# A change to a kernel

A Trainium2 kernel in raw Bass. Each change is traced through the code before it is run; then its result is given, and at the end why.

## The inputs

From the reference program:

~~~python
D_MODEL = 1024
BATCH = 1
SEQ = 256
DEPTH = 2
CHUNK = 64
Q_BLOCK = 128
HEAD_DIM = 64
MEM_LEN = 256
MEM_HEADS = 4
MEM_W = MEM_HEADS * HEAD_DIM
MIX_W = D_MODEL
BR_W = MIX_W - MEM_W
A_HEADS = BR_W // HEAD_DIM
B_HEADS = BR_W // (2 * HEAD_DIM)
LORA_W = 64
LORA_A = 64
N_A = DEPTH // 2
N_B = DEPTH - N_A
A_SHIFT = 3 * BR_W + LORA_W + LORA_A
A_IN = A_SHIFT + BR_W + 2 * MEM_W
B_IN = 2 * BR_W + 2 * MEM_W
NORM_EPS = 1e-6
LNX_EPS = 64e-5
DEPTH_2 = 1
N_META = 16
D_FF = 2816
RET_HEADS = 4
RET_DK = 256
RET_DV = 512
RET_CHUNK = 128
ATT_HEADS = 8
ATT_DH = 128
IDX_HEADS = 8
IDX_DH = 64
TOPK_MAX = 256
DSA_QBLOCK = 32
ROPE_THETA = 10000.0
EPS = 1e-6
RET_QK = RET_HEADS * RET_DK
RET_V = RET_HEADS * RET_DV
ATT_W = ATT_HEADS * ATT_DH
IDX_Q = IDX_HEADS * IDX_DH
IN_SPLITS = (RET_QK, RET_QK, RET_V, RET_V, ATT_W, ATT_W, ATT_W, IDX_Q, IDX_DH, IDX_HEADS, D_MODEL, D_MODEL)
D_IN = sum(IN_SPLITS)
_drawn_inputs = setup_inputs
def setup_inputs(seed=0):
    out = dict(first_inputs(seed))
    for name, value in second_inputs(seed + 1).items():
        if name != "x":
            out[name + "_2"] = value
    return out
def setup_inputs(seed=0):
    import zlib
    import numpy as np
    out = dict(_drawn_inputs(seed))
    spreads = {}
    factors = {'mem_norm': 7.294,
     'b_lam_q1': 2.758,
     'b_lam_k1': 4.443,
     'ffn1_norm_2': 8.0,
     'mix_norm_2': 5.692,
     'ffn2_norm_2': 21.468,
     'final_norm_2': 8.295}
    for name, (base, spread) in spreads.items():
        noise = np.random.default_rng([zlib.crc32(name.encode()), seed]).standard_normal(out[name].shape)
        drawn = base * np.exp(spread * noise) if base else spread * noise
        out[name] = __import__('jax').numpy.asarray(drawn.astype(out[name].dtype))
    for name, factor in factors.items():
        out[name] = (out[name] * factor).astype(out[name].dtype)
    return out
~~~

## The kernel

This version passes the check below. Parts that the changes do not touch are left out, as marked.

~~~python
import math
from contextlib import ExitStack
import numpy as np
import concourse.bass as bass
from concourse import mybir
P = 128
D = 1024
KT = D // P
S = 256
N_META = 16
T = S + N_META
MEM = 256
# ... lines 13 to 20 left out
RET_HEADS, RET_DV = 4, 512
# ... lines 22 to 44 left out
ALU = mybir.AluOpType
ACT = mybir.ActivationFunctionType
AX_X = mybir.AxisListType.X
N_RAW, N_SPLIT = 4, 3
SUMMED = {"x0": 8, "mo0": 6, "mo1": 6, "mix": 7, "ffn2": 6, "final": 7}
# ... lines 50 to 56 stand in the diff
LAYER0_LATE = [25, 26, 27, 28] + list(range(19, 25))
LAYER1_BETWEEN = [pair for h in range(1, BT) for pair in (("b_w_in", h), ("w_kv", h), ("w_kv", BT + h - 1))
                  if pair not in (("b_w_in", 1), ("b_w_in", 2))] \
    + [("w_kv", 2 * BT - 1)] + [("b_w_in", p) for p in list(range(12, 16)) + list(range(6, 12))]
def weight_order():
# ... lines 62 to 69 left out
    order += [("idx", p, KT) for p in [5, 4] + list(range(4))] + [("ret", p, KT) for p in range(16)]
    order += [("rv", p, KT) for p in range(16)] + [("rg", p, KT) for p in range(16)]
# ... lines 72 to 89 left out
TABLES_B = [("rcos", T), ("rsin", T), ("acos", T), ("asin", T), ("icos", T), ("isin", T), ("decay", RET_HEADS * KW),
# ... lines 91 to 111 left out
def const_tables():
# ... lines 113 to 130 left out
    dec = np.zeros((P, RET_HEADS, KW))
    for h in range(RET_HEADS):
# ... lines 133 to 149 left out
    def up(self, key):
        self.n += 1
        self.at[key] = self.n
        return self.sem, 1
    def past(self, key):
        return self.sem, self.at.get(key, 0) if Signal.counting else self.at[key]
# ... lines 156 to 158 left out
    def up(self, key):
        return self.whole.up((self.name, key))
    def past(self, key):
        return self.whole.past((self.name, key))
# ... lines 163 to 165 left out
    def wait_ge(self, sem, value):
        if self.met.get(sem, 0) < value:
            self.met[sem] = value
            self.engine.wait_ge(sem, value)
# ... lines 170 to 177 left out
    def take(self):
        return self.free.pop(0)
    def give(self, i, *events):
        self.free.append((i, events))
# ... lines 182 to 200 left out
def build(nc, xT, memT, metaT, vecs, tab_a, tab_r, tab_b, lora, w, outT):
    with ExitStack() as ctx:
        signals = []
        def sem(name):
            return ctx.enter_context(nc.semaphore(name))
        def signal(name):
            signals.append(Signal(sem(name)))
            return signals[-1]
        def steps_of(name, *names):
            whole = signal(name)
            return [Step(whole, n) for n in names]
        def sb(name, shape, scope=ctx, dt=F32):
            return scope.enter_context(nc.sbuf_tensor(name, shape, dt))
# ... lines 214 to 296 left out
        tmp2 = [sb(f"tmp2{i}", [P, T]) for i in range(7)]
# ... lines 298 to 313 left out
        rv = sb("rv", [P, 3, RET_HEADS * RET_DV])
# ... lines 315 to 338 left out
        by_chunk = lambda buf, i: buf[:, i, :].rearrange("p (c t) -> p c t", c=2)
        b4 = lambda a: a.unsqueeze(1).broadcast_to([P, 4, P])
        v4 = lambda a: a.rearrange("p (g n) -> p g n", g=4)
# ... lines 342 to 346 left out
        pair = lambda buf, j: buf[:, 2 * j:2 * j + 2, :]
        flat2 = lambda a: a.rearrange("p a b -> p (a b)")
        zdst = lambda panel: zl[:, :] if panel == 18 else (zr, zk, zv)[panel // BT][:, panel % BT, :]
        lanes_flat, blocks_flat = sqr_flat[:, 0:BLK * BLK], sqr_flat[:, BLK * BLK:2 * BLK * BLK]
        lanes = lanes_flat.rearrange("p (r c) -> p r c", r=BLK)
        blocks = blocks_flat.rearrange("p (m c) -> p m c", m=BLK)
        lanes_tmp, lanes_diag = zl[:, :], lanes_flat[:, 0:BLK * BLK:BLK + 1]
        col_first = lambda a: a.rearrange("p a c -> p c a")
        wu_w, wu_u = wu[:, 0:2, :], wu[:, 2:4, :]
        x_diag = wu[:, :, :].rearrange("p a b -> p (a b)")[:, 0:BLK * BLK].rearrange("p (m c) -> p m c", m=BLK)
# ... lines 357 to 360 left out
        quad = [slice(r * BLK, (r + 1) * BLK) for r in range(P // BLK)]
        low, high = slice(0, HD), slice(HD, P)
        def nlt_of(g):
            return work_flat[:, g * 512:(g + 1) * 512]
        def pieces(g):
            p, j = GROUPS[g]
            for q in range(4):
                yield q, 2 * j + q // 2, HD * p, (q % 2) * CH
# ... lines 369 to 385 left out
        in_hi, in_lo = signal("input_hi"), signal("input_lo")
# ... lines 387 to 389 left out
        th, lr_w, lr_sig, cum, lr_a, agate = (signal(n) for n in (
            "tanh", "lora_w", "lora_sig", "decay_sum", "lora_a", "a_gate"))
        inv_e, ed_e = signal("decay_inv"), signal("decay_exp")
        k_sq = signal("key_sq")
        k_norm, bt, ah = steps_of("keys_by_vector", "norm", "b_tilde", "a_hat")
# ... lines 395 to 402 stand in the diff
        vt_mm, vt_d, bk_mm, bk_d = (signal(n) for n in ("v_turn", "v_tok", "bk_turn", "bk_tok"))
        bon_mm, bon = signal("bonus_mm"), signal("bonus")
        mat_mm, mat_d, wmm, wd, umm, ud, ymm, yd, st_mm, st_d = (signal(n) for n in (
            "mat_mm", "mat", "w_mm", "w", "u_mm", "u", "y_mm", "y", "state_mm", "state"))
        ws_mm, wsd = signal("w_of_state_mm"), signal("w_of_state")
        ms, mtr, mo = steps_of("mem_att_by_tensor", "s", "turn", "o")
        mexp, mpt = steps_of("mem_att_by_scalar", "exp", "pt")
        mmax, mneg, mrec, mprob, ym = steps_of("mem_att_by_vector", "max", "neg", "rec", "prob", "y")
        qm_d, sg, gated = signal("q_mem"), signal("sigmoid"), signal("silu")
        gn_d, gn_sq = signal("gn_centred"), signal("gn_sq")
        gn_g, gn_w, gn = steps_of("gn_by_vector", "gain", "scaled", "y")
# ... lines 414 to 418 left out
        d_b, d_max, d_neg, d_rec, d_lam, d_mul, d_p, d_r = steps_of(
            "dif_by_vector", "bias", "max", "neg", "rec", "lam", "mul", "p", "r")
        d_s, d_tr, d_o = steps_of("dif_by_tensor", "s", "turn", "o")
        d_exp, d_pt, d_sq = steps_of("dif_by_scalar", "exp", "pt", "sq")
# ... lines 423 to 428 left out
        tk_m, tk_r, mk_a, mk_b, mk = steps_of("topk", "max", "out", "gt", "add", "mask")
# ... lines 430 to 432 left out
        rg_a, rg_s, rg_m, rg_x = (signal(n) for n in ("rg_in", "rg_sig", "rg_mul", "rg_out"))
        g2_m, g2 = signal("gate2_in"), signal("gate2")
        mg_r, mg_a, mg = signal("merge_ret"), signal("merge_att"), signal("merged")
        at_s, at_tr, at_o = steps_of("att_by_tensor", "s", "turn", "o")
        at_e, at_pt = steps_of("att_by_scalar", "exp", "pt")
        at_m, at_max, at_neg, at_rec, at_p = steps_of("att_by_vector", "masked", "max", "neg", "rec", "p")
        fin, fin_c = signal("final"), signal("final_scaled")
        fin_p = signal("final_by_pool")
        SRC = {
            "mem0": (lambda k: mh[:, k, :], lambda k: ml[:, k, :], in_lo, "mem0"),
            "mem1": (lambda k: mh1[:, k, :], lambda k: ml1[:, k, :], in_lo, "mem1"),
            "h0": (lambda k: xh[:, k, 0:S], lambda k: xl[:, k, 0:S], in_lo, "h0"),
            "y0": (lambda k: xh[:, k, 0:S], lambda k: xl[:, k, 0:S], in_lo, "y0"),
            "pre1": (lambda k: xh[:, k, 0:S], lambda k: xl[:, k, 0:S], in_lo, "pre1"),
            "kvn": (lambda k: kh[:, k, :], lambda k: kl[:, k, :], in_lo, "kvn"),
            "y1": (lambda k: xh[:, k, 0:S], lambda k: xl[:, k, 0:S], in_lo, "y1"),
            "ffn1": (lambda k: xh[:, k, :], lambda k: xl[:, k, :], in_lo, "ffn1"),
            "hid1": (lambda k: hid[1][0][:, k, :], lambda k: hid[1][1][:, k, :], f_lo, 1),
            "mix": (lambda k: xh[:, k, :], lambda k: xl[:, k, :], in_lo, "mix"),
            "mixq": (lambda k: xh[:, k, QS], lambda k: xl[:, k, QS], in_lo, "mix"),
            "yg": (lambda k: yh[:, k, :], lambda k: yl[:, k, :], in_lo, "yg"),
            "ya": (lambda k: xh[:, k, 0:S], lambda k: xl[:, k, 0:S], in_lo, "ya"),
            "mg": (lambda k: yh[:, k, :], lambda k: yl[:, k, :], in_lo, "mg"),
            "ffn2": (lambda k: xh[:, k, 0:S], lambda k: xl[:, k, 0:S], in_lo, "ffn2"),
            "hid2": (lambda k: hid[2][0][:, k, :], lambda k: hid[2][1][:, k, :], f_lo, 2),
        }
        def schedule():
            steps = []
            do = lambda *step: steps.append(step)
# ... lines 462 to 466 left out
            last_chunk = {}
# ... lines 468 to 471 left out
            def split_hi():
                n = len(n_hi)
                if n < len(STREAM):
                    buf, freed = split_ring.take()
                    n_hi.append(buf)
                    do("w_hi", n, buf, freed)
            def split_lo():
                n = len(ready)
                if n < len(STREAM):
                    do("w_lo", n, n_hi[n])
                    ready.append(n_hi[n])
                    load_next()
            def weights(name, panel, k0):
                n = n_used[0]
                assert STREAM[n][0:3] == (name, panel, k0), (STREAM[n], name, panel, k0)
                n_used[0] += 1
                lag = 1 if depth[0] > N_SPLIT else 0
                while len(ready) < min(n + depth[0] - lag, len(STREAM)):
                    while len(n_hi) < min(len(ready) + 1 + lag, n + depth[0], len(STREAM)) and split_ring.free:
# ... lines 491 to 500 stand in the diff
                        split_hi()
                    split_lo()
            def more_splits(base, n, *events):
                extra.extend(range(base, base + n))
                depth[0] += n
# ... lines 506 to 512 left out
            def give_split(buf, n):
                if buf in extra and depth[0] == N_SPLIT:
                    extra.remove(buf)
                else:
                    split_ring.give(buf, (used, n))
            late, kept, between, second = [], [], [], []
            def settle(last=True):
                flush_second()
                while late:
                    evac, panel, b, n = late.pop(0)
                    freed_by = evac(panel, b, n)
                    if freed_by is None:
                        kept.append(b)
                    else:
                        bank.give(b, *freed_by)
                if last:
                    flush_second()
            def flush_second():
                while second:
                    do(*second.pop(0))
            def project(name, panels, src, n_tok, evac, kt=KT, hook=None, keep=False):
                for panel in panels:
                    b, freed = bank.take()
                    for k0, nk in chunks_of(kt):
                        n, buf = weights(name, panel, k0)
                        do("mm", n, buf, b, freed if k0 == 0 else (), src, kt, n_tok)
                        give_split(buf, n)
                    last_chunk[name, panel] = n
                    if hook is not None:
                        hook()
                        hook = None
                    settle(last=False)
                    late.append((evac, panel, b, n))
                if not keep:
                    settle()
            def begin(items, part=range(KT)):
                group, given = [], []
                for name, panel, src, n_tok, evac in items:
                    b, freed = bank.take()
                    n, buf = weights(name, panel, 0)
                    last_chunk[name, panel] = n
                    group.append((n, buf, b, freed, src, n_tok))
                    given.append((evac, panel, b, n))
                do("mm_group", group, part, True, len(part) == KT)
                return group, given, len(part) == KT, [k for k in range(KT) if k not in part]
            def finish(begun):
# ... lines 559 to 561 left out
                for n, buf, *_ in group:
                    give_split(buf, n)
                settle(last=False)
                late.extend(given)
            def fill(n=1):
                for _ in range(n):
                    if between:
                        item = between.pop(0)
# ... lines 570 to 574 left out
                        project(name, [panel], src, n_tok, evac, keep=True)
            def need(name, panel):
                while (name, panel) in between:
                    fill()
                settle()
# ... lines 580 to 586 left out
            def token_major(fam, n_tok):
                pending = []
                def flush():
                    panel, t = pending.pop(0)
# ... lines 591 to 594 left out
                def evac(panel, b, n):
# ... lines 596 to 599 left out
                    pending.append((panel, t))
# ... lines 601 to 731 left out
            def keys(i):
# ... lines 733 to 746 left out
                if i % 2:
# ... lines 748 to 751 left out
                    waiting.append(two)
            def triangles():
                if waiting:
                    two = waiting.pop(0)
# ... lines 756 to 1005 left out
            def ffn(n):
# ... lines 1007 to 1033 left out
                def down_evac(panel, b, m):
                    do("residual", f"ffn{n}", panel, b, m)
                    second.append(("next_split", f"ffn{n}", panel, last_chunk[f"ffn{n}_up", FT - 1]))
                    if n == 2:
                        second.append(("final_scale", panel))
# ... lines 1039 to 1041 left out
                for panel in range(KT):
                    if panel == KT - 3:
                        fewer_splits()
                    project(f"ffn{n}_down", [panel], f"hid{n}", FFN_TOK[n], down_evac, kt=FT, keep=True)
                settle()
                assert not extra
                do("phase", f"ffn{n}", last_chunk[f"ffn{n}_down", KT - 1])
            assert not extra
            ffn(1)
            def idx_evac(panel, b, m):
# ... lines 1052 to 1060 left out
                held_iw.append(t)
# ... lines 1062 to 1071 left out
            finish(begin([("idx", 5, "mixq", S, idx_evac), ("idx", 4, "mix", T, idx_evac)]))
            mix_stat()
            project("idx", [0, 1], "mixq", S, idx_evac, keep=True)
            project("idx", [2, 3], "mixq", S, idx_evac, hook=turn_weights)
# ... lines 1076 to 1083 left out
            def choose():
                if choosing:
                    do("choose", *choosing.pop(0))
# ... lines 1087 to 1100 left out
            for which, p0, src, n_tok in (("q", 0, "mixq", S), ("k", 8, "mix", T)):
                for h in range(RET_HEADS):
                    project("ret", [p0 + 2 * h], src, n_tok, hold)
                    project("ret", [p0 + 2 * h + 1], src, n_tok, ret_rope(which))
                    bank.give(kept.pop(), *held["give"])
                    choose()
            rv_evac, flush = token_major("rv", T)
            for panel in range(16):
                project("rv", [panel], "mix", T, rv_evac, keep=True)
                choose()
            settle()
            flush()
            yr_ring, pr_ring = Ring(2), Ring(2)
            def ret_head(h):
# ... lines 1115 to 1118 left out
                yield
                yb, f_y = yr_ring.take()
                outs = []
                for e in range(4):
                    b, freed = bank.take()
                    t, f_t = tmp.take()
                    do("ret_o", h, e, pb, b, freed, t, f_t, yb, f_y)
                    bank.give(b, (rt_sq, (h, e)), (rt_c, (h, e)))
                    outs.append(t)
                pr_ring.give(pb, (rt_o, (h, 3)))
                yield
                def norm():
                    r, f_r = tmp.take()
                    b, freed = bank.take()
                    do("ret_n", h, outs, yb, r, f_r, b, freed)
                    bank.give(b, (rs_ln, f"ret{h}"))
                    for t in outs:
                        tmp.give(t, (rs_sum, f"ret{h}"))
                    tmp.give(r, (rt_y, (h, 3)))
                def rg_evac(panel, b, m):
# ... lines 1139 to 1153 stand in the diff
                a, f_a = tmp.take()
                s, f_s_ = tmp.take()
                do("rope", "aqk", panel, b, m, a, f_a, s, f_s_, None)
                tmp.give(a, (rp, ("aqk", panel)))
                tmp.give(s, (rp, ("aqk", panel)))
                return ((rp_b, ("aqk", panel)),)
            project("aqk", list(range(8)), "mixq", S, aqk_evac, keep=True)
            project("aqk", list(range(8, 16)), "mix", T, aqk_evac)
            av_evac, flush = token_major("av", T)
            project("av", list(range(8)), "mix", T, av_evac)
# ... lines 1164 to 1167 left out
            project("g2", list(range(16)), "mixq", S, gate2_evac)
# ... lines 1169 to 1172 left out
            def att_head(h):
# ... lines 1174 to 1179 left out
                yield
# ... lines 1181 to 1187 left out
                yield
                b, freed = bank.take()
                do("att_o", h, pt, b, freed, last_chunk["g2", 15])
                pr_ring.give(pt, (at_o, h))
                bank.give(b, (in_lo, ("ya", h)))
                yield
            heads, live = [att_head(h) for h in range(ATT_HEADS)], []
            for step in range(ATT_HEADS + 3):
                if step < ATT_HEADS:
                    live.append(heads[step])
                for g in list(live):
# ... lines 1199 to 1202 left out
                if step < KT:
                    project("ret_out", [step], "yg", S, ret_out_evac, kt=16)
            def att_out_evac(panel, b, m):
                do("att_out", panel, b, m)
                second.append(("merged_split", panel, last_chunk["ret_out", KT - 1]))
                return ((mg_a, panel),)
            project("att_out", list(range(KT)), "ya", S, att_out_evac)
            def mix_evac(panel, b, m):
                do("residual", "mix", panel, b, m)
                second.append(("next_split", "mix", panel, last_chunk["att_out", KT - 1]))
# ... lines 1213 to 1215 left out
            project("mix_out", list(range(2, KT)), "mg", S, mix_evac)
            do("phase", "mix", last_chunk["mix_out", KT - 1])
# ... lines 1218 to 1250 left out
        tmp_of = lambda fam: tmp2 if fam in ("rv", "av") else tmp1
# ... lines 1252 to 1289 left out
        def gpsimd_program(g):
            on = Lane(g)
            for kind, *a in steps:
                if kind == "mem_sq":
                    on.wait_ge(*in_lo.past(("h0", KT - 1)))
# ... lines 1295 to 1314 left out
                elif kind == "zero":
                    on.wait_ge(*in_lo.past(("h0", KT - 1)))
                    g.memset(blocks[:, 24:BLK, :], 0.0).then_inc(*blk_zero.up(0))
# ... lines 1318 to 1351 left out
                elif kind == "silu1":
                    which, i, t, f_t = a
                    buf = gm1 if which == "gm" else gate1
                    on.wait_ge(*sg.past(("1" + which, i)))
                    g.tensor_tensor(buf[:, i, :], buf[:, i, :], tmp1[t][:, :], ALU.mult).then_inc(
# ... lines 1357 to 1364 left out
                elif kind == "rope":
# ... lines 1366 to 1368 left out
                    g.tensor_tensor(ROPE[fam][2](panel), tmp2[t][:, 0:n_tok], tmp2[s][:, 0:n_tok], ALU.add).then_inc(
# ... lines 1370 to 1379 left out
        def scalar_program(s):
# ... lines 1381 to 1397 left out
            for kind, *a in steps:
                if kind == "w_hi":
                    n, buf, freed = a
# ... lines 1401 to 1403 left out
                    s.activation(splits[buf][0][:, 0:nk * P], raws[n % N_RAW][:, 0:nk * P], ACT.Copy).then_inc(
# ... lines 1405 to 1488 left out
                    which, i, b, n, t, freed = a
                    on.wait_ge(*used.past(n))
                    after(on, freed)
                    sigmoid(tmp1[t][:, :], banks[b][:, 0:S], ("0" + which, i))
                elif kind == "qm":
# ... lines 1494 to 1500 stand in the diff
                        o = slice(r * BLK, (r + 1) * BLK)
                        last = s.activation(blocks[o, 4 * g:4 * g + 4, :], v4(nlt_of(g))[o, :, o], ACT.Copy)
                    last.then_inc(*blk_d.up(g))
                elif kind == "lanes_out":
                    on.wait_ge(*xt_zero.past(0))
                    on.wait_ge(*ln_out.past("x"))
# ... lines 1507 to 1509 left out
                elif kind == "scatter":
                    on.wait_ge(*ln_out.past("t"))
                    for r in (2, 3):
                        last = s.activation(xt_m[quad[r], :, quad[r]], blocks[quad[r], 0:24, :], ACT.Copy)
                    last.then_inc(*xts.up("high"))
                    for r in (0, 1):
                        last = s.activation(xt_m[quad[r], :, quad[r]], blocks[quad[r], 0:24, :], ACT.Copy)
# ... lines 1517 to 1521 left out
                elif kind == "lev_xt":
                    n, b, freed = a
                    m = slice(8 * n, 8 * n + 8)
                    on.wait_ge(*t_mm.past((n, 5)))
                    for r in (0, 2):
                        last = s.activation(xt_m[quad[r], m, quad[r + 1]], by_eight(b)[quad[r], :, 0:BLK], ACT.Copy)
# ... lines 1528 to 1626 left out
                elif kind == "phase" and a[0] in (0, 1):
                    on.wait_ge(*in_lo.past((MO[a[0]][3], KT - 1)))
# ... lines 1629 to 1632 left out
                elif kind == "kv_split":
                    for k in range(KT):
                        on.wait_ge(*in_lo.past(("pre1", k)))
# ... lines 1636 to 1666 left out
                elif kind == "silu1":
                    which, i, t, f_t = a
                    buf = gm1 if which == "gm" else gate1
# ... lines 1670 to 1672 left out
                elif kind == "ffn_gate":
# ... lines 1674 to 1678 left out
                    s.activation(tmp2[g][:, c], tmp2[t][:, c], ACT.Sigmoid).then_inc(*f_s.up((n, panel)))
                elif kind == "ffn_up":
                    n, panel, b, m, t, g, u, f_u_ = a
                    on.wait_ge(*f_x.past((n, panel)))
                    s.activation(hid[n][0][:, panel, :], tmp2[t][:, 0:FFN_TOK[n]], ACT.Copy).then_inc(
# ... lines 1684 to 1707 left out
                elif kind == "ret_o":
                    h, e, pb, b, freed, t, f_t, yb, f_y = a
                    on.wait_ge(*rt_o.past((h, e)))
                    after(on, f_t)
                    s.activation(tmp2[t][:, 0:S], banks[b][:, 0:S], ACT.Square).then_inc(*rt_sq.up((h, e)))
                elif kind == "ret_n":
                    h, outs, yb, r, f_r, b, freed = a
                    after(on, f_r)
                    rsqrt(f"ret{h}", tmp2[r][:, 0:S], banks[b][:, 0:S])
                elif kind == "rg":
                    panel, b, m, t, f_t, g, f_g_, yb = a
                    tables(ACT.Sigmoid)
                    on.wait_ge(*rg_a.past(panel))
                    after(on, f_g_)
                    s.activation(tmp2[g][:, 0:S], tmp2[t][:, 0:S], ACT.Sigmoid).then_inc(*rg_s.up(panel))
                elif kind == "rg_split":
                    panel, t, g, yb = a
                    on.wait_ge(*rg_x.past(panel))
                    s.activation(yh[:, panel, :], tmp2[t][:, 0:S], ACT.Copy, scale=1.0).then_inc(
# ... lines 1727 to 1759 left out
        def vector_program(v):
# ... lines 1761 to 1767 left out
            for kind, *a in steps:
                if kind == "w_lo":
                    n, buf = a
                    c = slice(0, STREAM[n][3] * P)
                    hi, lo = splits[buf]
# ... lines 1773 to 1783 left out
                elif kind == "mem_split":
                    layer, = a
                    hi, lo = (mh1, ml1) if layer else (mh, ml)
                    for k in range(KT):
                        on.wait_ge(*in_hi.past((f"mem{layer}", k)))
                        v.scalar_tensor_tensor(lo[:, k, :], (mem_in1 if layer else mem_in)[:, k, :],
                                               col(f"memn{layer}", k),
                                               hi[:, k, :].bitcast(F32), ALU.mult, ALU.subtract).then_inc(
                            *in_lo.up((f"mem{layer}", k)))
# ... lines 1793 to 1817 left out
                elif kind == "x_split":
                    on.wait_ge(*rs.past("x0"))
                    for j in range(KT // 2 + 1):
                        if j < KT // 2:
                            two = slice(2 * j, 2 * j + 2)
# ... lines 1823 to 1825 left out
                        for k in (2 * j - 2, 2 * j - 1) if j else ():
                            on.wait_ge(*in_hi.past(("h0", k)))
                            v.scalar_tensor_tensor(xl[:, k, 0:S], sq_x[:, k, :], col("pre0", k),
                                                   xh[:, k, 0:S].bitcast(F32), ALU.mult, ALU.subtract).then_inc(
                                *in_lo.up(("h0", k)))
# ... lines 1831 to 1865 left out
                elif kind == "tri_0":
                    g, b = a
                    on.wait_ge(*in_hi.past(("mem0", KT - 1)))
                    on.wait_ge(*rs_sum.past("mem"))
                    on.wait_ge(in_tr, 16)
# ... lines 1871 to 1883 stand in the diff
                    on.wait_ge(*(ln.past(s - 1) if s > 1 else ln_in.past(0)))
                    prod = lanes_tmp[:, 0:s * n].rearrange("p (r c) -> p r c", r=s)
                    v.tensor_tensor(prod, lanes[:, 0:s, s:s + 1].broadcast_to([P, s, n]),
                                    lanes[:, s:s + 1, s + 1:BLK].broadcast_to([P, s, n]), ALU.mult).then_inc(
                        *ln_m.up(s))
                    on.wait_ge(*ln_m.past(s))
                    v.tensor_tensor(lanes[:, 0:s, s + 1:BLK], lanes[:, 0:s, s + 1:BLK], prod, ALU.add).then_inc(
                        *ln.up(s))
# ... lines 1892 to 1898 stand in the diff
                    on.wait_ge(*lr_sig.past(BT - 1))
                    v.memset(lanes_diag, 1.0).then_inc(*ln_in.up(0))
                elif kind == "lanes_out":
                    on.wait_ge(*ln.past(BLK - 2))
                    on.wait_ge(*used.past(STREAM.index(("w_mem0", 3, 0, KT))))
                    v.transpose(col_first(x_diag), lanes).then_inc(*ln_out.up("x"))
                    v.transpose(col_first(blocks), col_first(lanes)).then_inc(*ln_out.up("t"))
                elif kind == "lev_y":
                    n, level, b, freed = a
                    m = slice(8 * n, 8 * n + 8)
                    on.wait_ge(*xt_zero.past(0))
                    on.wait_ge(*y_mm.past((n, level)))
                    if level == 5:
                        for r in (1, 3):
                            last = v.tensor_copy(yy_m[quad[r], m, 0:BLK], by_eight(b)[quad[r], :, 0:BLK])
                    else:
                        last = v.tensor_copy(yy_m[high, m, :], by_eight(b)[high, :, :])
                    last.then_inc(*yy_d.up((n, level)))
                elif kind == "lev_xt":
                    n, b, freed = a
                    on.wait_ge(*x_mm.past(n))
                    v.tensor_copy(xx_m[quad[1], 8 * n:8 * n + 8, 0:BLK], by_eight(b)[quad[1], :, 0:BLK]).then_inc(
                        *xx_d.up(n))
# ... lines 1922 to 1998 left out
                elif kind == "branch0":
# ... lines 2000 to 2003 left out
                    v.tensor_tensor(xl[:, c, 0:S], qm0[:, :, :] if j == 3 else pair(ysb, j),
                                    xh[:, c, 0:S].bitcast(F32), ALU.subtract).then_inc(*in_lo.up(("y0", j)))
                elif kind == "branch":
# ... lines 2007 to 2011 left out
                    for k in ([i - 1] if 0 < i < BT - 1 else [i - 1, i] if i == BT - 1 else [i] if i else []):
                        on.wait_ge(*used.past(LAST_PRE1))
                        on.wait_ge(*in_hi.past(("y1", k)))
                        v.tensor_tensor(xl[:, k, 0:S], rh1[:, k, :] if k < BT else qm1[:, k - BT, :],
                                        xh[:, k, 0:S].bitcast(F32), ALU.subtract).then_inc(*in_lo.up(("y1", k)))
# ... lines 2017 to 2050 left out
                elif kind == "kv_split":
                    for k in range(KT):
                        on.wait_ge(*in_hi.past(("kvn", k)))
                        v.scalar_tensor_tensor(kl[:, k, :], x1(k), col("kvn", k), kh[:, k, :].bitcast(F32), ALU.mult,
                                               ALU.subtract).then_inc(*in_lo.up(("kvn", k)))
# ... lines 2056 to 2103 left out
                elif kind == "ffn_gate":
                    n, panel, b, m, t, f_t, g, f_g_ = a
                    times_rms(tmp2[t][:, 0:FFN_TOK[n]], b, m, f"ffn{n}", FFN_TOK[n], f_t).then_inc(*f_g.up((n, panel)))
                elif kind == "ffn_up":
# ... lines 2108 to 2110 left out
                    times_rms(tmp2[u][:, c], b, m, f"ffn{n}", FFN_TOK[n], f_u_).then_inc(*f_u.up((n, panel)))
                    on.wait_ge(*f_s.past((n, panel)))
                    v.tensor_tensor(gate, gate, tmp2[g][:, c], ALU.mult).then_inc(*f_gs.up((n, panel)))
                    on.wait_ge(*f_gs.past((n, panel)))
                    v.tensor_tensor(gate, gate, tmp2[u][:, c], ALU.mult).then_inc(*f_x.up((n, panel)))
# ... lines 2116 to 2139 left out
                elif kind == "rope":
# ... lines 2141 to 2146 left out
                    c = slice(0, n_tok)
                    v.tensor_tensor(tmp2[t][:, c], banks[b][:, c], cos, ALU.mult).then_inc(*rp_a.up((fam, panel)))
                    after(on, f_s_)
                    v.tensor_tensor(tmp2[s_][0:64, c], banks[b][64:128, c], sin[0:64, :], ALU.mult)
                    v.tensor_tensor(tmp2[s_][64:128, c], banks[b][0:64, c], sin[64:128, :], ALU.mult).then_inc(
# ... lines 2152 to 2159 left out
                elif kind == "idx_w":
                    b, m, t, f_t = a
                    times_rms(tmp2[t][:, 0:S], b, m, "mix", S, f_t).then_inc(*iw_t.up(0))
# ... lines 2163 to 2174 left out
                elif kind == "score":
# ... lines 2176 to 2180 left out
                    for j, (q0, n, wd_) in enumerate(QT):
                        c = slice(QO[j], QO[j] + wd_)
# ... lines 2183 to 2186 left out
                elif kind == "choose":
                    j, i = a
                    q0, n, wd_ = QT[j]
                    c = slice(QO[j], QO[j] + wd_)
# ... lines 2191 to 2205 left out
                elif kind == "ret_rope":
# ... lines 2207 to 2211 left out
                    c = slice(0, n_tok)
                    cos, sin = tabb("rcos")[:, T - n_tok:T], tabb("rsin")[:, T - n_tok:T]
                    after(on, f_t[0])
                    v.tensor_tensor(tmp2[t[0]][:, c], banks[b1][:, c], cos, ALU.mult)
                    after(on, f_t[1])
                    v.tensor_tensor(tmp2[t[1]][:, c], banks[b2][:, c], sin, ALU.mult).then_inc(*rr_v.up((which, h, 1)))
                    after(on, f_t[2])
                    v.tensor_tensor(tmp2[t[2]][:, c], banks[b2][:, c], cos, ALU.mult)
                    after(on, f_t[3])
                    v.tensor_tensor(tmp2[t[3]][:, c], banks[b1][:, c], sin, ALU.mult).then_inc(*rr_v.up((which, h)))
# ... lines 2222 to 2229 left out
                elif kind == "ret_o":
                    h, e, pb, b, freed, t, f_t, yb, f_y = a
                    on.wait_ge(*rt_sq.past((h, e)))
                    after(on, f_y)
                    v.tensor_copy(yr[yb][:, e, :], banks[b][:, 0:S]).then_inc(*rt_c.up((h, e)))
                elif kind == "ret_n":
                    h, outs, yb, r, f_r, b, freed = a
                    on.wait_ge(*rs.past(f"ret{h}"))
                    for e in range(4):
                        on.wait_ge(*rt_c.past((h, e)))
                        v.tensor_tensor(yr[yb][:, e, :], yr[yb][:, e, :], tmp2[r][:, 0:S], ALU.mult).then_inc(
                            *rt_y.up((h, e)))
                elif kind == "rg":
# ... lines 2243 to 2249 stand in the diff
                    on.wait_ge(*rt_y.past((panel // 4, panel % 4)))
# ... lines 2251 to 2256 stand in the diff
                elif kind == "gate2":
                    panel, b, m = a
                    dst = (merged if panel < 8 else gatt)[:, panel % 8, :]
                    times_rms(dst, b, m, "mix", S).then_inc(*g2_m.up(panel))
                elif kind == "ret_out":
# ... lines 2262 to 2266 left out
                elif kind == "att_s":
# ... lines 2268 to 2285 left out
                    for j, (q0, n, wd_) in enumerate(QT):
                        c = slice(QO[j], QO[j] + wd_)
                        last = v.tensor_scalar(pb[:, c], pb[:, c], st[:, 6 + j:7 + j], None, ALU.mult)
                    last.then_inc(*at_p.up(h))
                elif kind == "att_o":
# ... lines 2291 to 2293 left out
                    v.tensor_tensor(xl[:, h, 0:S], banks[b][:, 0:S], xh[:, h, 0:S].bitcast(F32), ALU.subtract).then_inc(
                        *in_lo.up(("ya", h)))
# ... lines 2296 to 2305 left out
                elif kind == "merged_split":
# ... lines 2307 to 2309 left out
                    v.tensor_tensor(yl[:, panel, :], merged[:, panel, :], yh[:, panel, :].bitcast(F32),
                                    ALU.subtract).then_inc(*in_lo.up(("mg", panel)))
# ... lines 2312 to 2318 left out
        def tensor_program(pe):
# ... lines 2320 to 2324 left out
            for kind, *a in steps:
                if kind == "mm":
                    n, buf, b, freed, src, kt, n_tok = a
                    k0, nk = STREAM[n][2:4]
                    hi, lo = splits[buf]
# ... lines 2330 to 2333 left out
                    for k in range(k0, k0 + nk):
                        c = slice((k - k0) * P, (k - k0 + 1) * P)
# ... lines 2336 to 2341 left out
                elif kind == "mm_group":
                    group, part, first, last_part = a
                    for n, buf, b, freed, src, n_tok in group:
# ... lines 2345 to 2347 left out
                    for k in part:
                        for n, buf, b, freed, src, n_tok in group:
                            hi, lo = splits[buf]
                            x_hi, x_lo, ready, tag = SRC[src]
                            ps, c = banks[b][:, 0:n_tok], slice(k * P, (k + 1) * P)
# ... lines 2353 to 2417 left out
                elif kind == "lev_y":
                    n, level, b, freed = a
                    on.wait_ge(*(ln_out.past("x") if level == 5 else xx_d.past(n)))
                    if level == 6:
                        on.wait_ge(*xts.past("x"))
                    for g in (2 * n, 2 * n + 1):
                        on.wait_ge(*nlt_d.past(g))
# ... lines 2425 to 2435 left out
                elif kind == "lev_xt":
                    n, b, freed = a
                    on.wait_ge(*yy_d.past((n, 5)))
                    on.wait_ge(*ln_out.past("t"))
# ... lines 2440 to 2451 left out
                elif kind == "lev_t":
                    n, b, freed = a
                    on.wait_ge(*yy_d.past((n, 6)))
# ... lines 2455 to 2686 left out
                elif kind == "ret_o":
                    h, e, pb, b, freed, t, f_t, yb, f_y = a
# ... lines 2689 to 2697 left out
                elif kind == "ret_n":
                    h, outs, yb, r, f_r, b, freed = a
# ... lines 2700 to 2741 left out
        block = ctx.enter_context(nc.Block())
# ... lines 2743 to 2767 left out
        return nc.dram_tensor(name, a.shape, _mybir.dt.from_np(a.dtype), kind="ExternalInput").ap()
# ... lines 2769 to 2820 left out
~~~

## The check

Each version is built for the chip and then run in the instruction-level simulator with its race detector on. The run must end, and the outputs must be finite and agree with the reference within bounds. A version can fail by a data race, a semaphore race, a deadlock, NaN or inf, wrong values, a read of memory that it has not written, or a refusal by the build. The simulator fills memory that was never written with NaN and refuses most reads of bytes that still belong to an earlier tile. The race detector takes semaphore waits and drains, with what follows from them, as order. Queue order serves between TensorE's matmuls and transposes, except in the row-tile case below; on another engine it does not order a compute instruction's write after an earlier compute instruction's read, whatever the distance. It also counts as data races, when nothing orders them, two engines on one PSUM bank and 32-partition quadrant, reads included; two matmuls from different row tiles of one tiling mode into one bank and quadrant; and two Pool instructions in which different Q7 cores both read or both write the same 16 partitions, the cores being counted from each operand's start partition. A wait on an engine's compute instruction covers its earlier compute instructions. Most reads of SBUF or PSUM bytes last written under another tensor's name are refused, padding included.

## Change 1, to the kernel above

~~~diff
--- before.py
+++ after.py
@@ -50,7 +50,6 @@
 N_EXTRA, N_EXTRA1 = 4, 2
 WC = 8 * P
 BLK = 32
-TRI_LAST = 5
 LAYER0_KEYS = [("a_w_in", p) for p in (12, 7, 13)] \
     + [pair for i in range(4) for pair in (("w_mem0", i), ("a_w_in", 8 + i), ("a_w_in", 14 + i))] \
     + [("a_w_in", p) for p in range(6)]
@@ -395,8 +394,8 @@
         k_f = signal("key_factor")
         k_ai, k_mod, ktil, bon_r, bon_t, bon_l, rhat, bg, gl = steps_of(
             "keys_by_pool", "a_inv", "mod", "k_tilde", "bonus_r", "bonus_in", "bonus_lnb", "r_hat", "bonus_gated", "gate_scaled")
-        nlt_d, blk_v, ln_in, ln_m, ln, ln_out, xx_d, yy_d = steps_of(
-            "inverse_by_vector", "nlt", "block", "lanes_in", "lane_product", "lane", "lanes_out", "x", "y")
+        nlt_d, ln_in, ln_m, ln, ln_out, xx_d, yy_d = steps_of(
+            "inverse_by_vector", "nlt", "lanes_in", "lane_product", "lane", "lanes_out", "x", "y")
         blk_d, xts, xt_d, ed_kept = steps_of("inverse_by_scalar", "block", "scattered", "t", "decay_end")
         nl_mm, y_mm, x_mm, t_mm = steps_of("inverse_by_tensor", "l", "y", "x", "t")
         xt_zero, blk_zero = steps_of("inverse_zeroed", "t", "blocks")
@@ -491,10 +490,13 @@
                         split_hi()
                     if len(n_hi) == len(ready):
                         break
+                    while tween:
+                        tween.pop(0)()
                     split_lo()
                 if len(n_hi) < n + depth[0] and split_ring.free:
                     split_hi()
                 return n, ready[n]
+            tween = []
             def prefetch(n):
                 while len(ready) < min(n_used[0] + n, len(STREAM)):
                     if len(n_hi) == len(ready):
@@ -1139,15 +1141,43 @@
                     a, f_a = tmp.take()
                     s, f_s_ = tmp.take()
                     do("rg", panel, b, m, a, f_a, s, f_s_, yb)
-                    second.append(("rg_split", panel, a, s, yb))
+                    to_gate.append((panel, a, s, yb))
                     tmp.give(a, (in_lo, ("yg", panel)))
                     tmp.give(s, (rg_x, panel))
                     return ((rg_a, panel),)
                 choose()
-                project("rg", list(range(4 * h, 4 * h + 4)), "mixq", S, rg_evac, hook=norm, keep=h == RET_HEADS - 1)
+                for panel in range(4 * h, 4 * h + 4):
+                    b, freed = bank.take()
+                    tween.append(gate_stage)
+                    n, buf = weights("rg", panel, 0)
+                    while tween:
+                        tween.pop(0)()
+                    split_gated()
+                    do("mm", n, buf, b, freed, "mixq", KT, S)
+                    give_split(buf, n)
+                    last_chunk["rg", panel] = n
+                    if panel == 4 * h:
+                        norm()
+                    late.append((rg_evac, panel, b, n))
+                gate_tile()
+                split_gated()
                 yr_ring.give(yb, (in_lo, ("yg", 4 * h + 3)))
                 yield
+            to_gate, to_split = [], []
+            def gate_tile():
+                while to_gate:
+                    to_split.append(to_gate.pop(0))
+                    do("rg_mul", *to_split[-1])
+            def gate_stage():
+                gate_tile()
+                settle()
+            def split_gated():
+                while to_split:
+                    do("rg_split", *to_split.pop(0))
             skewed(ret_head(h) for h in range(RET_HEADS))
+            gate_stage()
+            gate_tile()
+            split_gated()
             assert not choosing
             do("phase", "ret", last_chunk["rg", 15])
             def aqk_evac(panel, b, m):
@@ -1494,7 +1524,7 @@
                     j, b, n = a
                     on.wait_ge(*used.past(n))
                     s.activation(qm0[:, j, :], banks[b][:, 0:S], ACT.Copy).then_inc(*qm_d.up(j))
-                elif kind == "tri_blocks" and a[0] != TRI_LAST:
+                elif kind == "tri_blocks":
                     g = a[0]
                     on.wait_ge(*nlt_d.past(g))
                     for r in range(P // BLK):
@@ -1871,13 +1901,6 @@
                     on.wait_ge(*nl_mm.past(g))
                     v.tensor_tensor(v4(nlt_of(g)), v4(banks[b][:, :]), b4(tabr("neg_up")), ALU.mult).then_inc(
                         *nlt_d.up(g))
-                elif kind == "tri_blocks" and a[0] == TRI_LAST:
-                    g = a[0]
-                    on.wait_ge(*nlt_d.past(g))
-                    for r in range(P // BLK):
-                        o = slice(r * BLK, (r + 1) * BLK)
-                        last = v.tensor_copy(blocks[o, 4 * g:4 * g + 4, :], v4(nlt_of(g))[o, :, o])
-                    last.then_inc(*blk_v.up(g))
                 elif kind == "lane":
                     s, = a
                     n = BLK - 1 - s
@@ -1892,7 +1915,7 @@
                 elif kind == "lanes_in":
                     on.wait_ge(*blk_zero.past(0))
                     for g in range(6):
-                        on.wait_ge(*(blk_v if g == TRI_LAST else blk_d).past(g))
+                        on.wait_ge(*blk_d.past(g))
                     v.transpose(col_first(lanes), col_first(blocks)).then_inc(*ln_in.up(1))
                     on.wait_ge(*ln_in.past(1))
                     on.wait_ge(*agate.past(BT - 1))
@@ -2243,7 +2266,7 @@
                     panel, b, m, t, f_t, g, f_g_, yb = a
                     y = tmp2[t][:, 0:S]
                     times_rms(y, b, m, "mix", S, f_t).then_inc(*rg_a.up(panel))
-                elif kind == "rg_split":
+                elif kind == "rg_mul":
                     panel, t, g, yb = a
                     y = tmp2[t][:, 0:S]
                     on.wait_ge(*rg_s.past(panel))
@@ -2251,6 +2274,9 @@
                     v.tensor_tensor(y, y, yr[yb][:, panel % 4, :], ALU.mult).then_inc(*rg_m.up(panel))
                     on.wait_ge(*rg_m.past(panel))
                     v.tensor_tensor(y, y, tmp2[g][:, 0:S], ALU.mult).then_inc(*rg_x.up(panel))
+                elif kind == "rg_split":
+                    panel, t, g, yb = a
+                    y = tmp2[t][:, 0:S]
                     on.wait_ge(*in_hi.past(("yg", panel)))
                     v.tensor_tensor(yl[:, panel, :], y, yh[:, panel, :].bitcast(F32), ALU.subtract).then_inc(
                         *in_lo.up(("yg", panel)))
~~~

### Trace

1. The hunks in order.
 - `TRI_LAST` is removed.
 - `blk_v` leaves the `steps_of` list for `inverse_by_vector`.
 - `weights` runs callables from a new list `tween` before each `split_lo()`.
 - `ret_head` replaces `project("rg", ...)` with a hand-written loop. New lists `to_gate` and `to_split`, and new functions `gate_tile`, `gate_stage` and `split_gated`, work on the tmp ring, the bank ring, `yr_ring`, `rg_*`, `in_hi` and `in_lo`.
 - The scalar `tri_blocks` branch now takes every g, and the vector branch goes.
 - `lanes_in` waits on `blk_d` for all six groups.
 - The vector `rg_split` is divided into `rg_mul` (two multiplies) and `rg_split` (the subtract).

2. Triangle hunks. For g = 5 the scalar engine now waits `nlt_d.past(5)`, copies four quadrants from `nlt_of(5)` to `blocks[o, 20:24, :]`, and raises `blk_d.up(5)`. Both operands are in SBUF, and the same branch already served g = 0..4. `lanes_in` waits on `blk_d.past(5)` before the transpose. Every wait on `blk_v` in the printed lines goes with it. The zeroed part `blocks[:, 24:BLK, :]` does not overlap columns 20..23. This closes on `on.wait_ge(*blk_d.past(g))`.

3. `tween` in `weights`. It is assigned after the nested function's definition, and Python looks the closure name up at the call. The first visible `weights` call must come after the assignment, which stands directly below the function. Outside `rg` the list is empty, so other projections are unaffected.

4. Emission order in the new loop. At panel p, one `gate_stage` runs, either inside `weights` or in the `while tween` after it. It first calls `gate_tile()`, which emits `rg_mul` for whatever `to_gate` holds, and then `settle()`, which evacuates `late`. `late` holds panel p-1, so `rg_evac(p-1)` emits `rg(p-1)` and fills `to_gate`. After that `split_gated()` emits `rg_split` for what `gate_tile` moved, namely p-2. The order is therefore `rg_mul(p-2)`, `rg(p-1)`, `rg_split(p-2)`, `mm(p)`. In the earlier version `settle` called `flush_second()` first, so `rg_split(p-2)` preceded `rg(p-1)`.

5. Question: can `rg(p-1)` take a tmp buffer that only `rg_split(p-2)` frees? `rg_evac` takes a and s, then gives a back with `(in_lo, ("yg", panel))` and s with `(rg_x, panel)`. `take` is `free.pop(0)` and `give` appends, so the ring is first in, first out. There are seven `tmp2` buffers. The ring's constructor is left out, and seven is assumed. Two heads' `outs` (four each) cannot both be held in seven, so `ret_o` of head h+1 must come after `norm` of head h. `norm` sits inside h's third stage, so `ret_o` follows that whole stage.

6. Head 0. After `ret_o(0)`, four buffers o0..o3 are held and f0, f1, f2 are free.
 - Panel 0: `late` is empty. `norm` takes r = f0 and then gives o0..o3 and r. Free: f1, f2, o0, o1, o2, o3, f0.
 - Panel 1: `rg(0)` takes f1, f2. Free: o0, o1, o2, o3, f0, f1, f2.
 - Panel 2: `rg_mul(0)`, then `rg(1)` takes o0, o1, then `rg_split(0)`. Free: o2, o3, f0, f1, f2, o0, o1.
 - Panel 3: `rg_mul(1)`, then `rg(2)` takes o2, o3, then `rg_split(1)`. Free: f0, f1, f2, o0, o1, o2, o3.
 - End of head: `gate_tile` and `split_gated` emit `rg_mul(2)` and `rg_split(2)`. Panel 3 stays in `late`.
 No take so far has hit a buffer whose release is emitted later.

7. Head 1. `ret_o(1)` takes f0, f1, f2, o0, whose events (`rt_y(0,3)`, yg 0, rg_x 0, yg 1) are all emitted. Free: o1, o2, o3.
 - Panel 4: `gate_tile` finds `to_gate` empty. `settle` emits `rg(3)`, with a = o1 and s = o2. They go back with events `in_lo ("yg", 3)` and `rg_x 3`. Free: o3, o1, o2. `split_gated` finds nothing. After the matmul `norm` takes r = o3, then gives f0, f1, f2, o0 and o3. Free: o1, o2, f0, f1, f2, o0, o3.
 - Panel 5: `gate_tile` emits `rg_mul(3)`. `settle` emits `rg(4)`, which takes a = o1, freed by `in_lo ("yg", 3)`, and s = o2, freed by `rg_x 3`. Only then does `split_gated` emit `rg_split(3)`.

8. What the engines do with that. In the vector program `rg(4)` runs `times_rms(y, b, m, "mix", S, f_t)`, with f_t = `in_lo` past ("yg", 3). The sole increment for that key is the vector's own `in_lo.up(("yg", panel))` in `rg_split(3)`, which stands later in the same vector stream. The Trainium skill says that the VectorE queue is strict FIFO and each engine has its own instruction stream, so the vector engine waits for an instruction behind it. The scalar `rg(4)` waits for `rg_a(4)`, which never comes, and the tensor engine stops when banks or splits run out. The body of `times_rms` is not printed, but passing f_t to it is the only place the buffer's release can be honoured.

9. Could the wait be satisfied another way? `wait_ge` drops a wait only if `met` already holds the value, and nothing earlier on the vector waits for yg 3 or a later `in_lo` value, since the printed `in_lo` increments are vector ones in program order. `past` in the final pass gives the full count including yg 3, and the counting pass is what lets this forward reference build. A smaller ring does not help: with six buffers `norm` would take o1 in its turn and `ret_n` would wait on the same event. Extra tmp takers in `choose` are absent, since it emits only `(j, i)`. The left-out lines 1115 to 1118 of the first stage could take a buffer, but they are not seen to.

10. Remaining places. `yr_ring.give(yb, ...)` for head 0 also names yg 3, which is emitted in head 1's loop before `ret_o(2)`, so that one closes. The bank held by `late` across `ret_o` leaves one fewer free, and `ret_o` gives each bank back at once. The final `gate_stage`, `gate_tile` and `split_gated` drain panel 15. The split of `rg_mul` from `rg_split` keeps the `rg_x` to `in_hi` to `in_lo` chain.

11. Weighing. The triangle change closes. The ring trace gives a vector self-wait at panel 4, on every schedule, because it follows from emission order alone. Nothing earlier is found to race. The forecast is that the run stops with the vector engine waiting on `in_lo` for panel 3. The remaining doubt lies in the unseen ring size and `times_rms`.

Verdict before the run: it deadlocks (chance of passing: 8 in 100).

### Result

The version deadlocked.

~~~text
DeadlockException: Deadlock detected!
simulate(): machine quiescent with 43 timeline(s) still parked — deadlock:
  core 0 I-13025: parked on SemWait { wait: SyncWait { sync_type: semaphore, id: 115, ant_name: Some("weights_lo"), wait_mode: sem_ge_imm, wait_value: Some(195), wait_reg: None }, receive_overhead_ns: 29 }
  core 0 I-1
~~~

## Trying a fix

Steps 7 and 8 found it: vector `rg(4)` waits for yg 3 ahead of its own `rg_split(3)`. The message, cut after its first entry, shows I-13025 parked on `weights_lo` >= 195, likely the tensor engine starved of the vector's later `w_lo`; 43 timelines stand behind it.

~~~diff
--- before.py
+++ after.py
@@ -1158,4 +1158,6 @@
                     last_chunk["rg", panel] = n
                     if panel == 4 * h:
+                        gate_tile()
+                        split_gated()
                         norm()
                     late.append((rg_evac, panel, b, n))
~~~

The panel held over a head boundary is now multiplied and split before `norm` and before the next panel takes its buffers, so `rg(4)`, `rg(8)` and `rg(12)` wait only for earlier instructions. Inside a head the just-released buffers stay at the ring's tail, so the deferred split stays. Scalar `rg_split(3)` precedes the rsqrt and needs nothing later. The remaining risk is a fault behind the deadlock or in a left-out line; passing is likely. Chance of passing: 83 in 100.

The patched version passed the check.

The run confirms that emitting panel 3's split before later takers ends the deadlock; the patched version was not run on a chip. It cures the fault, but in the loop turns of panels 4, 8 and 12 the multiply and split of panels 3, 7 and 11 become adjacent. By the same hand count, which assumes seven buffers, `split_gated()` could follow `norm()`; this was not run. "43 timelines stand behind it" is wrong: the 43 include I-13025. Calling it the tensor engine guesses at left-out lines.

## Why change 1 failed

The rule comes from the code: a ring's release event must be emitted before the user that waits for it, when both stand in one engine's stream. Before the change, `settle` called `flush_second()` first, and with `keep` false it flushed again at the end of heads 0 to 2, so no split stayed pending over a head boundary. The Trainium skill calls the VectorE queue strict FIFO, so a chip would hang too (not run).

The trace in hindsight. Steps 5 to 8 decided it and hold on recount. Step 9 is false where it says "with six buffers `norm` would take o1 in its turn"; recounted, `rg(3)` has o3 and f0 there and `norm` takes o3, still with yg 3, so the conclusion stands. Step 5 assumed the ring size, and step 8 the body of `times_rms`; both are left out. Step 9's claim that nothing earlier waits for a later `in_lo` value also rests on unseen lines. The patched version leaves both `give` lines in place and only emits the pending multiply and split earlier, and it passes, which bears out the emission order as the fault. The printed message does not itself show the wait on panel 3.

To carry over. When a change delays the step that raises a buffer's release event, check that the builder emits that step before any taker that waits for it in the same engine's stream, or returns the buffer to its ring only afterwards. For a taker on another engine, check that the delayed step does not itself depend, through other waits, on that taker. Run the ring by hand across the head boundary, where the first pops of a still-pending buffer can occur.
